# A change to a kernel

A Trainium2 kernel in Tile. Each change is traced through the code before it is run; then its result is given, and at the end why.

## The inputs

From the reference program:

~~~python
D_MODEL = 2048
BATCH = 1
SEQ = 256
DEPTH = 1
N_META = 16
N_HEADS = 8
N_KV_HEADS = 2
HEAD_DIM = 128
ATTN_WIDTH = N_HEADS * HEAD_DIM
KV_WIDTH = N_KV_HEADS * HEAD_DIM
N_IDX_HEADS = 16
IDX_DIM = 64
TOPK_MAX = 256
CONV_WIDTH = D_MODEL // 2
CONV_K = 3
D_FF = 5632
ROPE_THETA = 500000.0
ROT_DIV = 4
Q_BLOCK = 128
EPS = 1e-6
kernel_name = "hybrid_dsa_shortconv_macaron_block"
SPLITS = [ATTN_WIDTH, KV_WIDTH, KV_WIDTH, N_IDX_HEADS * IDX_DIM, IDX_DIM, N_IDX_HEADS,
          CONV_WIDTH, CONV_WIDTH, CONV_WIDTH, D_MODEL, D_MODEL]
IN_COLS = int(sum(SPLITS))
SPLIT_POINTS = [int(v) for v in np.cumsum(SPLITS)[:-1]]
_drawn_inputs = setup_inputs
def setup_inputs(seed: int = 0) -> dict:
    key = jax.random.key(seed)
    ks = jax.random.split(key, 20)
    f32 = jnp.float32
    def w(k, shape, fan_in):
        return jax.random.normal(k, shape, f32) * (fan_in ** -0.5)
    def gain(k, shape):
        return 1.0 + 0.02 * jax.random.normal(k, shape, f32)
    L = DEPTH
    return {
        "x": jax.random.normal(ks[0], (BATCH, SEQ, D_MODEL), f32),
        "meta_tokens": jax.random.normal(ks[1], (N_META, D_MODEL), f32),
        "ffn1_norm_g": gain(ks[2], (L, D_MODEL)),
        "ffn1_w_gate": w(ks[3], (L, D_MODEL, D_FF), D_MODEL),
        "ffn1_w_up": w(ks[4], (L, D_MODEL, D_FF), D_MODEL),
        "ffn1_w_down": w(ks[5], (L, D_FF, D_MODEL), D_FF),
        "mix_norm_g": gain(ks[6], (L, D_MODEL)),
        "w_in": w(ks[7], (L, D_MODEL, IN_COLS), D_MODEL),
        "q_norm_g": gain(ks[8], (L, HEAD_DIM)),
        "k_norm_g": gain(ks[9], (L, HEAD_DIM)),
        "conv_w": w(ks[10], (L, CONV_K, CONV_WIDTH), CONV_K),
        "conv_b": 0.01 * jax.random.normal(ks[11], (L, CONV_WIDTH), f32),
        "w_attn_branch": w(ks[12], (L, ATTN_WIDTH, D_MODEL), ATTN_WIDTH),
        "w_conv_branch": w(ks[13], (L, CONV_WIDTH, D_MODEL), CONV_WIDTH),
        "w_out": w(ks[14], (L, D_MODEL, D_MODEL), D_MODEL),
        "ffn2_norm_g": gain(ks[15], (L, D_MODEL)),
        "ffn2_w_gate": w(ks[16], (L, D_MODEL, D_FF), D_MODEL),
        "ffn2_w_up": w(ks[17], (L, D_MODEL, D_FF), D_MODEL),
        "ffn2_w_down": w(ks[18], (L, D_FF, D_MODEL), D_FF),
    }
def setup_inputs(seed=0):
    import zlib
    import numpy as np
    out = dict(_drawn_inputs(seed))
    spreads = {}
    factors = {'ffn1_norm_g': 4.243,
     'q_norm_g': 84.061,
     'k_norm_g': 27.85,
     'conv_b': 48.138,
     'ffn2_norm_g': 7.819}
    for name, (base, spread) in spreads.items():
        noise = np.random.default_rng([zlib.crc32(name.encode()), seed]).standard_normal(out[name].shape)
        drawn = base * np.exp(spread * noise) if base else spread * noise
        out[name] = __import__('jax').numpy.asarray(drawn.astype(out[name].dtype))
    for name, factor in factors.items():
        out[name] = (out[name] * factor).astype(out[name].dtype)
    return out
~~~

## The kernel

This version passes the check below. Parts that the changes do not touch are left out, as marked.

~~~python
from contextlib import ExitStack
import numpy as np
import concourse.bass as bass
import concourse.tile as tile
from concourse import mybir
from concourse._compat import with_exitstack
F32 = mybir.dt.float32
F32R = mybir.dt.float32r
AF = mybir.ActivationFunctionType
ALU = mybir.AluOpType
AX = mybir.AxisListType
P = 128
D = 2048
KD = D // P
FF = 5632
NF = FF // P
FHALF = NF // 2
GROUPS = 6, 5
SEQ = 256
META = 16
T = META + SEQ
H = 8
G = 2
HD = 128
HI = 16
DI = 64
CW = 1024
KC = CW // P
TOPK = 64
EPS = 1e-6
THETA = 500000.0
NEG = -3.0e38
GONE = -3.4e38
GONE_CUT = -3.2e38
SCALE = HD ** -0.5
TT = [(0, META), (META, P), (META + P, P)]
KT = [(0, P), (P, P), (2 * P, META)]
TAIL = P - META
SEEN = [META, META + P, T]
SIDE = [None, slice(0, META + P), slice(META + P, META + P + T)]
BOTH = META + P + T
NKW = DI + HI
SMALL = 3 * KD + 3 * KC + KC + 2 * HD
ROPE = 2 * 16 + 2 * 8
MM_BUFS = 4
RAW_BUFS = 3
SPLIT_BUFS = 4
AHEAD = 3
MORE = 0
MORE_RAW = 1
WARM = 4, 4, 1
LINE = 64
PITCH = 5 * LINE
LATER = LINE - META
SUB = 1024
HALF = 512
# ... lines 57 to 62 stand in the diff
JOBS_EVERY = 5
JOBS = 46
MID_JOBS = 10
MID_FROM = 3
MID_EVERY = 5
LATE_FROM = 4
LATE_EVERY = 6
DOWN_MIXED = {6: (6, 8, 9, 10), 5: (5, 6, 7)}
RAW = 2048
LAG = dict(
    spread=(0, 0, 1, 1), gather=(0, 0, 0), silu=(1, 1), times=(1,), turn=(1, 1), move=4, hi=(28, 33),
    lo=(28, 33), last_times=(1,), last_turn=(5, 5, 8, 10), last_split=12, half=(3, 3), drain=(2, 4, 3),
    act_combos=(4, 12, 19, 32), factors=(7, 10, 12), out=(1, 1, 5, 17), act_split=(9, 14, 25, 33),
# ... lines 76 to 89 stand in the diff
class Stream:
    def __init__(self, nc, raw_pool, split_pool):
        self.nc, self.raw_pool, self.split_pool = nc, raw_pool, split_pool
        self.loads, self.subs = [], []
        self.raw, self.ready = {}, {}
        self.n_loaded = self.n_split = self.at = 0
        self.blocks, self.waiting, self.steps = [], [], []
        self.first = []
        self.kept, self.done = 0, set()
        self.more, self.turn, self.ahead = [], 0, AHEAD
        self.more_raw, self.n_raw = [], 0
    def add(self, src, n, width, cuts=()):
        per = min(SUB // width, SUB // P)
        g = len(self.loads)
        self.loads.append((src, n * width, cuts))
        at = [0, *cuts, n] if cuts else [*range(0, n, per), n]
        for a, b in zip(at, at[1:]):
            view = lambda a=a, b=b: self.raw[g][:, a * width : b * width]
            self.subs.append((view, b - a, width, (g,) if b == n else ()))
    def add_part(self, name, src, made=None):
        def load(x):
            self.loads.append((x, x.shape[1], ()))
            return len(self.loads) - 1
        if name in "0A":
            self.own = load(src if name == "0" else src[:, HALF:]), name == "A" and load(made)
        g = self.own[name in "CD"]
        a, b = {"0": (0, 2), "1": (2, 4), "A": (0, 2), "B": (2, 3), "C": (0, 2), "D": (2, 4)}[name]
        self.subs.append((lambda: self.raw[g][:, a * HALF : b * HALF], b - a, HALF, (g,) if name in "1BD" else ()))
    def load_one(self, between=(), queues=()):
        src, n, cuts = self.loads[self.n_loaded]
        self.n_raw = (self.n_raw + 1) % (RAW_BUFS + len(self.more_raw))
        raw = self.more_raw[0] if self.more_raw and not self.n_raw else self.raw_pool.tile([P, RAW], F32, name="raw")
        at = [0, *(c * P for c in cuts), n]
        for a, b in zip(at, at[1:]):
            (queues.pop(0) if queues else self.nc.sync).dma_start(raw[:, a:b], src[:, a:b])
            if between:
                between.pop(0)()
        self.raw[self.n_loaded] = raw
        self.n_loaded += 1
    def load(self, upto, between=(), queues=()):
        between, queues = list(between), list(queues)
        while self.n_loaded < upto:
            self.load_one(between, queues)
    def fill(self):
        while self.n_loaded < min(len(self.loads), self.kept + RAW_BUFS + len(self.more_raw)):
            self.load_one()
    def split(self, upto):
        nc = self.nc
        while self.n_split < min(upto, len(self.subs)):
            view, kk, width, done = self.subs[self.n_split]
            self.fill()
            raw = view()
            n = kk * width
            hi, lo = self.place()
            nc.scalar.activation(hi[:, :n], raw, AF.Copy)
            nc.vector.tensor_sub(lo[:, :n], raw, hi[:, :n].bitcast(F32))
            self.ready[self.n_split] = [
                (hi[:, i * width : (i + 1) * width], lo[:, i * width : (i + 1) * width]) for i in range(kk)
            ]
            self.n_split += 1
            self.done.update(done)
            while self.kept in self.done:
                self.kept += 1
            self.fill()
    def place(self):
        if self.more:
            self.turn = (self.turn + 1) % (SPLIT_BUFS + len(self.more))
            if self.turn < len(self.more):
                return self.more[self.turn]
        return [self.split_pool.tile([P, SUB], F32R, name=n) for n in ("whi", "wlo")]
    def put(self, fn, slot):
        (self.waiting if slot % 2 else self.first).append((self.at + slot // 2, fn))
    def later(self, fn, lag=1, least=0):
        self.waiting.append((max(self.at + lag - 1, least), fn))
    def early(self, fn, lag=1, least=0):
        self.first.append((max(self.at + lag - 1, least), fn))
    def run(self, queue, upto):
        due = sorted((w for w in queue if w[0] <= upto), key=lambda w: w[0])
        queue[:] = [w for w in queue if w[0] > upto]
        for _, fn in due:
            fn()
    def next(self):
        if not self.blocks:
            self.run(self.first, self.at)
            if self.steps:
                self.steps.pop(0)()
            self.split(self.at + 1 + self.ahead)
            self.run(self.waiting, self.at)
            self.blocks = self.ready.pop(self.at)
            self.at += 1
        return self.blocks.pop(0)
    def rest(self):
        out, self.blocks = self.blocks, []
        return out
    def flush(self):
        while self.first or self.waiting:
            at = min(w[0] for w in self.first + self.waiting)
            self.run(self.first, at)
            self.run(self.waiting, at)
@with_exitstack
def tile_decoder_layer(
    ctx: ExitStack,
    tc: tile.TileContext,
    h_in: bass.AP,
    small_in: bass.AP,
    rope_in: bass.AP,
    cbias_in: bass.AP,
    ident_in: bass.AP,
    wgu1: bass.AP,
    wd1: bass.AP,
    wk: bass.AP,
    wkw: bass.AP,
    wv: bass.AP,
    wqi: bass.AP,
    wq: bass.AP,
    wcv: bass.AP,
    wgc: bass.AP,
    wga: bass.AP,
    wo: bass.AP,
    wgu2: bass.AP,
    wd2: bass.AP,
    out: bass.AP,
):
    nc = tc.nc
    const = ctx.enter_context(tc.tile_pool(name="const", bufs=1))
    raw_pool = ctx.enter_context(tc.tile_pool(name="rawp", bufs=RAW_BUFS))
    split_pool = ctx.enter_context(tc.tile_pool(name="splitp", bufs=SPLIT_BUFS))
    tmp = ctx.enter_context(tc.tile_pool(name="tmp", bufs=2))
    psum = ctx.enter_context(tc.tile_pool(name="psum", bufs=MM_BUFS, space=bass.MemoryType.PSUM))
    ctx.enter_context(tc.manual_schedule())
    st = Stream(nc, raw_pool, split_pool)
    def chunks(src, i0, i1, width=P):
        for i in range(i0, i1):
            st.add(src[i], RAW // width, width)
    st.add(wgu1[0], RAW // P, P, (4, 8, 12))
    st.add(wgu1[1], RAW // P, P, (4, 8))
    for c in range(2):
        chunks(wgu1, max(2, c * 2 * FHALF), (c + 1) * 2 * FHALF)
        chunks(wd1, c * FHALF, (c + 1) * FHALF)
    chunks(wk, 0, G)
    st.add(wkw, KD, NKW)
    chunks(wv, 0, G)
    chunks(wqi, 0, 8, 512)
    chunks(wq, 0, 8, 512)
    chunks(wcv, 0, 3 * KC)
    chunks(wgc, 0, KD * 3 // 2, 512)
    chunks(wga, 0, KD * 3 // 2, 512)
    chunks(wo, 0, KD, 512)
    gu = down = 0
    made = []
# ... lines 240 to 256 stand in the diff
    first = const.tile([P, KD + KD * T], F32, name="first")
    h = first[:, KD:].rearrange("p (k t) -> p k t", t=T)
    ht = [
        first[:, KD + 4 * T * i :][:, :1024].rearrange("p (j c) -> p j c", j=2) for i in (3, 0, 1, 2)
    ]
    act = const.tile([P, KD, 2, PITCH], F32R, name="act")
    few = const.tile([P, 4, T], F32, name="few")
    ssq, R, R2 = [few[:, 0], few[:, 1]], few[:, 2], few[:, 3]
    rcol = const.tile([P, 3, 32], F32, name="rcol")
    sums = const.tile([P, 4, 2], F32, name="sums")
    small = const.tile([P, SMALL], F32, name="small")
    rope = const.tile([P, 3, ROPE], F32, name="rope")
    cbias = const.tile([P, BOTH], F32, name="cbias")
    ident = const.tile([P, P], F32, name="ident")
    ones = const.tile([P, P], F32, name="ones")
    const.tile([P, 88], F32, name="fill")
    tmp.tile([P, 48], F32, name="fill", bufs=1)
    nc.gpsimd.memset(ones, 1.0)
    def nothing():
        pass
    def load_h(k0, k1):
        a, b = KD + k0 * T if k0 else 0, KD + k1 * T
        return lambda: nc.sync.dma_start(first[:, a:b], h_in[:, a:b])
    load_h(0, 1)()
    st.load(
        3,
        [load_h(1, 2), load_h(2, 4), nothing, load_h(4, 6), nothing, load_h(6, 10), nothing, load_h(10, 16)],
        [nc.scalar, nc.scalar],
    )
    nc.scalar.activation(rcol[:, 0, :6], ones[:, :6], AF.Copy)
    def tables():
        nc.sync.dma_start(small, small_in)
        nc.sync.dma_start(ident, ident_in)
        nc.sync.dma_start(rope, rope_in)
        nc.sync.dma_start(cbias, cbias_in)
    st.later(tables, 16)
    o = 3 * KD
    gains = [first[:, :KD]] + [small[:, i * KD : (i + 1) * KD] for i in (1, 2)]
    cw = small[:, o : o + 3 * KC].rearrange("p (c k) -> p c k", k=3)
    cb = small[:, o + 3 * KC : o + 4 * KC]
    gq = small[:, o + 4 * KC : o + 4 * KC + HD]
    gk = small[:, o + 4 * KC + HD : o + 4 * KC + 2 * HD]
    def mm_tile(name="mm"):
        return psum.tile([P, 512], F32, name=name, tag="mm")
    def aux_tile(name="aux"):
        return psum.tile([P, 2, 512], F32, name=name, tag="aux", bufs=2)
    warm = mm_tile("warm")
    for n in WARM:
        nc.tensor.matmul(
            warm[:, : n * P].rearrange("p (a t) -> p a t", t=P),
            ones, ones[:, None, :].to_broadcast([P, n, P]), start=True, stop=True,
        )
    def mac(ps, whi, wlo, xhi, xlo, first, last):
        nc.tensor.matmul(ps, whi, xhi, start=first, stop=False)
        nc.tensor.matmul(ps, whi, xlo, start=False, stop=False)
        nc.tensor.matmul(ps, wlo, xhi, start=False, stop=last)
    def fmajor(ps, xhi, xlo, n):
        for k in range(n):
            whi, wlo = st.next()
            mac(ps, whi, wlo, xhi(k), xlo(k), k == 0, k == n - 1)
    def pair(ps, whi, wlo, x, first, last):
        nc.tensor.matmul(ps.rearrange("p (a t) -> p a t", a=2), whi, x, start=first, stop=False)
        nc.tensor.matmul(ps[:, :SEQ], wlo, x[:, 0, :], start=False, stop=last)
    def paired(ps, x, n):
        for k in range(n):
            whi, wlo = st.next()
            pair(ps, whi, wlo, x(k), k == 0, k == n - 1)
    def tokens(ps_of, x, n):
        k = 0
        while k < n:
            blocks = [st.next()] + st.rest()
            for j, ps in ps_of.items():
                for i, (whi, wlo) in enumerate(blocks):
                    xhi, xlo = x(k + i, j, 0), x(k + i, j, 1)
                    nc.tensor.matmul(ps, xhi, whi, start=k + i == 0, stop=False)
                    nc.tensor.matmul(ps, xhi, wlo, start=False, stop=False)
                    nc.tensor.matmul(ps, xlo, whi, start=False, stop=k + i == n - 1)
            k += len(blocks)
    def trio(ps, x, w, first, last):
# ... lines 336 to 350 stand in the diff
            else:
                s1, s2, s3, s4 = (lambda part, q=q, i=i: mixed[i](q, part) for q in range(4))
                p1, p2, p3, p4 = (m[1], of(k, 1)), (c[1, 0], of(k + 1, 1)), (c[1, 1], s4), (c[2, 0], of(k + 1, 2))
# ... lines 354 to 360 stand in the diff
        for unit, last in plan:
            blocks = blocks + [st.next()] + st.rest()
            for ps, xx, b in unit:
                trio(ps, xx, blocks[b], id(ps) not in flat[:at], id(ps) not in flat[at + 1 :])
                at += 1
            blocks = [] if unit else blocks
            if last:
                after_mixed()
    def act_tokens(k, j, part):
        t0, n = TT[j]
        return act[:, k, part, LATER + t0 : LATER + t0 + n]
    def joined(out, ps):
        u = tmp.tile([P, T], F32, name="u", tag="sq")[:, :SEQ]
        nc.scalar.activation(u, ps[:, SEQ:], AF.Copy)
        nc.vector.tensor_add(out, ps[:, :SEQ], u)
    def add_to(x, ps, scale, pairs):
        n = x.shape[1]
        nc.vector.scalar_tensor_tensor(x, ps[:, :n], scale, x, op0=ALU.mult, op1=ALU.add)
        if pairs:
            u = tmp.tile([P, T], F32, name="u", tag="sq")[:, :SEQ]
            nc.scalar.activation(u, ps[:, SEQ:], AF.Copy, scale=scale)
            nc.vector.tensor_add(x, x, u)
    def split_into(hi, lo, src):
        nc.scalar.activation(hi, src, AF.Copy)
        nc.vector.tensor_sub(lo, src, hi.bitcast(F32))
    def parts(at):
        return (lambda k, c0=0, c1=T: act[:, k, 0, at + c0 : at + c1]), (
            lambda k, c0=0, c1=T: act[:, k, 1, at + c0 : at + c1]
        )
    def next_act(d, gain, c0, at, by_vector=False):
        x = h[:, d, c0:]
        g = gain[:, d : d + 1]
        hi, lo = (f(d, c0) for f in parts(at))
        if by_vector:
            nc.vector.tensor_scalar(hi, x, g, None, op0=ALU.mult)
        else:
            nc.scalar.activation(hi, x, AF.Copy, scale=g)
        nc.vector.scalar_tensor_tensor(lo, x, g, hi.bitcast(F32), op0=ALU.mult, op1=ALU.subtract)
    def square(d, c0):
        x = h[:, d, c0:]
        to = ssq[d % 2][:, c0:]
        sq = to if d < 2 else tmp.tile([P, T], F32, name="sq")[:, c0:]
        nc.scalar.activation(sq, x, AF.Square)
        if d > 1:
            nc.vector.tensor_add(to, to, sq)
    def rsqrt(dst, src, shape, scale, view=lambda x: x):
        n, m = shape
        v, y, z = (view(tmp.tile([P, T], F32, name=f"rs_{i}", bufs=1)[:n, :m]) for i in "vyz")
        def root():
            nc.vector.tensor_scalar(v, src, scale, EPS, op0=ALU.mult, op1=ALU.add)
            nc.scalar.activation(z, v, AF.Sqrt)
        def inverse():
            nc.vector.reciprocal(y, z)
            nc.vector.tensor_mul(z, y, y)
            nc.vector.tensor_mul(z, z, v)
            nc.vector.tensor_scalar(z, z, -0.5, 1.5, op0=ALU.mult, op1=ALU.add)
            nc.vector.tensor_mul(dst, y, z)
        return root, inverse
    def turned(dst, src, rows, cols):
        nc.vector.transpose(dst[rows * 32 : rows * 32 + 32], src[cols * 32 : cols * 32 + 32])
    def norm(row, lag, cols=False):
        box = {}
        def two(x):
            return x.rearrange("p (a t) -> p a t", a=2)
        def total():
            nc.vector.tensor_add(ssq[0], ssq[0], ssq[1])
        def across():
            for i in range(2):
                nc.tensor.matmul(row[:, i], ones, two(ssq[0])[:, i], start=True, stop=True)
            box[0] = rsqrt(two(R), row, (P, T), 1.0 / D, two)
        def inverse():
            box[0][1]()
# ... lines 433 to 450 left out
    def job(place, src, to, at, every, touch):
        box = {}
        def load():
# ... lines 454 to 456 left out
            nc.gpsimd.dma_start(box["x"], src)
        def sums(n):
            b12, b11, b22, b21 = (box["x"][:, i * HALF : (i + 1) * HALF] for i in range(4))
            to, a, b, op = (
                (b22, b22, b12, "sub"), (b12, b12, b11, "sub"), (b11, b22, b11, "add"), (b21, b21, b11, "sub")
            )[n]
            getattr(nc.vector, f"tensor_{op}")(to, a, b)
# ... lines 464 to 466 left out
        st.later(lambda: nc.gpsimd.dma_start(to, box["x"]), 1, at + every + 4)
    def ffn_features():
        n = T
        xhi, xlo = parts(LATER)
        with tc.tile_pool(name="ffn1", bufs=2, reuse_waits="tile") as fp:
# ... lines 472 to 483 left out
            for i, (src, to) in enumerate(made[:JOBS]):
                job(
                    lambda: fp.tile([P, RAW], F32, name="made", bufs=3), src, to,
# ... lines 487 to 534 left out
    def ffn_tokens():
        with ExitStack() as pools:
# ... lines 537 to 539 left out
            order_of = [*FIRST_MIXED, *(i for i in MIXED if i not in FIRST_MIXED)]
# ... lines 541 to 543 left out
            def known(key, x):
                assert key in written, key
                return x
            mixed = {
                i: lambda q, part, i=i: known(i, kept[i][q - 1][:, part] if q else halves[:, 2 * i, part, 1])
                for i in MIXED
# ... lines 550 to 553 left out
            st.more_raw = [fp.tile([P, RAW], F32, name="raws") for _ in range(MORE_RAW)]
# ... lines 555 to 564 left out
            def put(fns, slots):
                for fn, slot in zip(fns, slots, strict=True):
                    st.put(fn, slot)
            def combos(x, i, parts, key):
# ... lines 569 to 580 left out
                for part in parts:
                    n = part.shape[1]
                    out += halves_of(part[:, :, 0], part[:, :, 1], z[:, q : q + n])
# ... lines 584 to 607 left out
            def down_sum(g, n, i):
                def of(q, part):
                    if not q:
                        return known((g, i), middle[:, 2 * i, part, 1])
                    x = homes(g, n)
                    return known((g, i), x[q - 1][:, 0, part] if len(x) == 3 else x[0][:, q - 1, part])
# ... lines 614 to 617 left out
            root, inverse = rsqrt(rcol[:, 0, :2], sums[:, 0], (P, 2), 1.0 / D)
# ... lines 619 to 622 left out
            put((add_up, root, lambda: (inverse(), nc.scalar.activation(rcol[:, 1, :2], rcol[:, 0, :2], AF.Copy, scale=0.5), written.add("rcol"))), LAG["factors"])
            ends = u[:, 0::3]
            def spread(m):
                add = nc.vector.tensor_add
                return (
                    lambda: nc.scalar.activation(u[:, 1], m[1], AF.Copy),
                    lambda: add(u[:, 0], m[6], u[:, 1]),
                    lambda: add(u[:, 2], m[7], u[:, 0]),
                    lambda: add(ends, m[5][:, None, :].to_broadcast([P, 2, 512]), u[:, 0::2]),
                )
# ... lines 633 to 642 left out
            def silu():
                s = gate_of()
                return [
                    lambda j=j: nc.scalar.activation(s[:, j - 1], s[:, j - 1], AF.Silu, scale=known("rcol", rcol[:, 0, j - 1 : j]))
                    for j in (1, 2)
                ]
            def times():
                s = gate_of()
                return [lambda: nc.vector.tensor_mul(s, ends, s)]
            def turn_gated(box):
                s = gate_of()
                def one(j):
                    if j == 0:
                        box["x"] = fp.tile([P, 4, 2, P], F32, name="mt")
                    turn_block(box["x"], s, j)
                return [lambda j=j: one(j) for j in range(2)]
            def split_blocks(to, box):
                out = []
                for j in range(2):
                    x = lambda j=j: box["x"][:, :, j].rearrange("p r (f b) -> p f r b", f=4)
                    hi, lo = (to[:, :, i, j * P : (j + 1) * P].rearrange("p f (r b) -> p f r b", r=4) for i in range(2))
                    out += [
                        lambda x=x, hi=hi: nc.scalar.activation(hi, x(), AF.Copy),
                        lambda x=x, hi=hi, lo=lo: nc.vector.tensor_sub(lo, x(), hi.bitcast(F32)),
                    ]
                return out[::2], out[1::2]
            def split_last(to, m, f, g):
                split_into(to[:, :, 0], to[:, :, 1], m)
                written.update({("mid", g, f, 0), ("mid", g, f, 1)})
            turns = [0]
            def banks():
                sides = []
                for _ in range(2):
                    one, two = mm_tile("one"), mm_tile("two")
                    sides.append((aux_tile("three"), one, two))
                x, one, two = sides[turns[0] % 2]
                c = {(1, 0): x[:, 0], (2, 0): x[:, 1], (1, 1): one, (2, 1): two}
                y, six, seven = sides[1 - turns[0] % 2]
                turns[0] += 1
                return x, c, {1: y[:, 0], 5: y[:, 1], 6: six, 7: seven}
            def out_columns(d, j):
                queue = nc.gpsimd if st.n_loaded < len(st.loads) else (nc.sync, nc.scalar)[j - 1]
                queue.dma_start(out[j - 1, :, d * 512 : (d + 1) * 512], ht[d][:, j - 1])
            def half_to(to, x, j):
                scale = known("rcol", rcol[:, 1, j - 1 : j])
                nc.vector.scalar_tensor_tensor(to, x, scale, to, op0=ALU.mult, op1=ALU.add)
            def halves_to(to, x):
                for j in (1, 2):
                    half_to(to[:, j - 1], x[:, j - 1], j)
            def gather_down(d, x, c, last):
                if not last:
                    return [lambda: halves_to(ht[d], x)] + [
                        lambda j=j: half_to(ht[d + 1][:, j - 1], c[j, 1], j) for j in (1, 2)
                    ]
                def one(j, q):
                    half_to(ht[d + q][:, j - 1], c[j, q], j)
                    out_columns(d + q, j)
                return [lambda j=j, q=q: one(j, q) for j in (1, 2) for q in (0, 1)]
            def fifth(q, part):
                return known("fifth", below[:, 0, q - 1, part] if q else below[:, 1, 0, part])
            def put_last(i, slots, base):
                fns = act_combos(i)
                for fn, at in zip(fns, 5 * (slots[0],) + 8 * (slots[1],), strict=True):
                    (st.waiting if at % 2 else st.first).append((base + at // 2, fn))
            for g, n in enumerate(GROUPS):
                for f in range(n):
                    box = {}
                    x, c, m = banks()
                    if f == g == 0:
                        for i, *slots in zip(order_of, LAG["act_combos"], LAG["act_split"]):
                            if i in order_of[3:]:
                                st.put(lambda i=i, slots=slots, base=st.at: put_last(i, slots, base), LAG["factors"][-1] + 1)
                            else:
                                put(act_combos(i), 5 * (slots[0],) + 4 * (slots[1],))
                    now = {i: mixed[i] for i in (MIXED if f or g else FIRST_MIXED)}
                    if (g, f) in FIVE:
                        now[FIFTH] = fifth
                    if (g, f) == (g, 1 - g) and any(at[0] == g for at in FIVE):
# ... lines 721 to 727 stand in the diff
                    if f < n - 1:
                        put(times(), LAG["times"])
                        put(turn_gated(box), LAG["turn"])
                        st.put(lambda box=box: move_blocks(box["x"]), LAG["move"])
                        his, los = split_blocks(to, box)
                        for j in range(2):
                            st.put(his[j], LAG["hi"][j])
                            st.put(lambda lo=los[j], f=f, g=g, j=j: (lo(), written.add(("mid", g, f, j))), LAG["lo"][j])
                    else:
                        put(times(), LAG["last_times"])
                        def turn(r, box=box):
                            if r == 0:
                                box["m"] = fp.tile([P, 4, SEQ], F32, name="mt")
                            turn_columns(box["m"], gate_of(), r)
                        put([lambda r=r: turn(r) for r in range(4)], LAG["last_turn"])
                        st.put(lambda to=to, box=box, f=f, g=g: split_last(to, box["m"], f, g), LAG["last_split"])
                def middle_tokens(k, j, part, g=g):
                    return known(("mid", g, k // 4, j - 1), mid[:, k, part, (j - 1) * P : j * P])
                for q, (i, *slots) in enumerate(zip(DOWN_MIXED[n], LAG["below"], LAG["below_split"])):
                    fns = down_combos(g, q, i)
                    first = fns[0]
                    fns[0] = lambda first=first, i=i, g=g: ([known(("mid", g, i // 2, j), 0) for j in range(2)], first())
                    put(fns, 5 * (slots[0],) + (len(fns) - 5) * (slots[1],))
                for d in (0, 2):
                    x, c, m = banks()
                    every = (*DOWN_MIXED[n], *LAST_MORE)
                    now = {i: down_sum(g, every.index(i), i) for i in down_mixed(g, d)}
                    if g and d:
                        for i, *slots in zip(LAST_MORE, LAG["late_below"], LAG["late_split"]):
                            put(down_combos(g, every.index(i), i), 5 * (slots[0],) + 4 * (slots[1],))
# ... lines 758 to 764 stand in the diff
    def features(u):
        for d in ks[u]:
            next_act(d, gains[0], 0, LATER, d == 0)
    for u in range(len(ks)):
        if u <= AHEAD:
            features(u)
            st.split(u + 1)
        else:
            st.early(lambda u=u: features(u), u - AHEAD + 1)
    for d in range(KD):
        st.later(lambda d=d: square(d, 0), 5 + d * 7 // KD)
    ffn_features()
    late = {}
    with ExitStack() as mix:
        a_hi, a_lo = parts(LATER)
        mp = mix.enter_context(tc.tile_pool(name="mix", bufs=1, reuse_waits="tile"))
        small_pool = mix.enter_context(ExitStack())
        mw = small_pool.enter_context(tc.tile_pool(name="mixw", bufs=2, reuse_waits="tile"))
        zz = [mp.tile([P, 1024], F32, name=f"zz{j}", tag=f"zz{j}") for j in range(2)]
        qiT = mp.tile([P, 8, SEQ], F32, name="qiT", tag="tA")
        late_tiles = {}
# ... lines 786 to 793 stand in the diff
        nc.gpsimd.memset(vt[2], 0.0)
        keys = mp.tile([P, 3 * (META + T) + BOTH], F32, name="keys", tag="keys")
        kall = keys[:, : 3 * (META + T)].rearrange("p (g t) -> p g t", g=3)
        acc = keys[:, 3 * (META + T) :]
        zk = [mp.tile([P, G * HD + (NKW if j else HD)], F32, name=f"zk{j}") for j in range(3)]
        steps = st.steps
        def squares(ss, z, nh):
            for i in range(nh):
                junk = mw.tile([P, HD], F32, name="junk", bufs=1)[: z.shape[0]]
                nc.scalar.activation(junk, z[:, i, :], AF.Square, accum_out=ss[:, i : i + 1])
        def scaled(z, rr, nh, gain):
            for i in range(nh):
                nc.scalar.activation(z[:, i, :], z[:, i, :], AF.Copy, scale=rr[:, i : i + 1])
            nc.vector.tensor_mul(z, z, gain[:, None, :].to_broadcast([z.shape[0], nh, HD]))
        def rotation(z, j, rows, nh, half, at):
            cs = rope[:rows, j, at : at + half][:, None, :].to_broadcast([rows, nh, half])
            sn = rope[:rows, j, at + half : at + 2 * half][:, None, :].to_broadcast([rows, nh, half])
            x1, x2 = z[:, :, :half], z[:, :, half : 2 * half]
            t = mw.tile([P, 4, P], F32, name="rot", tag="rot", bufs=1)
            w = [t[:rows, i, : nh * half].rearrange("p (h d) -> p h d", d=half) for i in range(4)]
            def products():
                nc.vector.tensor_mul(w[0], x1, cs)
                nc.vector.tensor_mul(w[1], x2, sn)
                nc.vector.tensor_mul(w[2], x2, cs)
                nc.vector.tensor_mul(w[3], x1, sn)
            def sums():
                nc.vector.tensor_sub(x1, w[0], w[1])
                nc.vector.tensor_add(x2, w[2], w[3])
            return products, sums
        def rotate(*args):
            for fn in rotation(*args):
                fn()
        def take(dst, ps, j):
            n = TT[j][1]
            nc.scalar.activation(dst[:n], ps, AF.Copy, scale=rcol[:n, j, :1])
        ps = aux_tile("norm")
        norm(ps[:, 0, :T].rearrange("p (a t) -> p a t", a=2), 2, True)
        zf = {}
        def soft_tile(name):
            return mw.tile([P, 2, BOTH], F32, name=name, tag="soft")
        def visit(*fns):
            return lambda: [fn() for fn in fns]
        def keep(i, ps, rows):
            if i % 3 == 0:
                zf[i // 3] = soft_tile("zf").rearrange("p a t -> p (a t)")[:, : 3 * T].rearrange("p (i t) -> p i t", i=3)
            to = zf[i // 3][:rows, i % 3, :]
            if i < 3:
                nc.scalar.activation(to, ps[:rows, :T], AF.Copy)
            else:
                nc.vector.tensor_mul(to, ps[:, :T], R)
        for i, rows in enumerate((HD, HD, NKW, HD, HD)):
            ps = mm_tile("pkv")
            fmajor(ps[:rows, :T], a_hi, a_lo, KD)
            st.later(lambda i=i, ps=ps, rows=rows: keep(i, ps, rows))
        def kv_turn(j):
            px = aux_tile("pkv")
            for i, rows in enumerate((HD, HD, NKW, HD, HD)):
                c = (i % 3) * HD
                t0 = (TT[j], KT[j - 1])[i // 3][0]
                nc.tensor.transpose(
                    px[:, i // 3, c : c + rows], zf[i // 3][:rows, i % 3, t0 : t0 + P], ident[:rows, :rows]
                )
            st.later(
                lambda: (
                    take(zk[j], px[:, 0, : G * HD + NKW], j),
                    nc.scalar.activation(vt[j - 1], px[:, 1, : G * HD], AF.Copy),
                )
            )
        def few_turn():
            for q in range(4):
                n = 3 if q < DI // 32 else 2
                to = zk[0].rearrange("p (i c b) -> p c i b", c=4, b=32)[:, q, :n]
                turned(to, zf[0][:, :n, :32], 0, q)
                to = vt[2].rearrange("p (i c b) -> p c i b", c=4, b=32)[:, q]
                turned(to, zf[1][:, :G, T - 32 :], 0, q)
# ... lines 869 to 873 left out
        hss = mp.tile([P, 16], F32, name="hss")
        hrr = mp.tile([P, 16], F32, name="hrr")
# ... lines 876 to 896 left out
        def k_turn(j):
# ... lines 898 to 901 left out
            def after():
# ... lines 903 to 907 left out
            st.later(after)
# ... lines 909 to 917 left out
        for i in range(2):
            pi = {j: mm_tile(f"pi{j}") for j in (1, 2)}
            tokens(pi, act_tokens, KD)
# ... lines 921 to 944 left out
        def index(p, lag):
# ... lines 946 to 955 left out
            def after():
# ... lines 957 to 966 left out
            st.later(after, lag)
# ... lines 968 to 972 left out
        def mask():
# ... lines 974 to 976 left out
            for to, at, n in ((0, 0, c), (c, c + SEQ, META), (c + META, c, SEQ)):
                nc.vector.tensor_tensor(
                    acc[:, to : to + n], a[:, at : at + n], cbias[:, at : at + n], op=ALU.min
                )
        pw, pT = {}, {}
        def scores(p, lag):
# ... lines 983 to 994 left out
            def after():
# ... lines 996 to 1017 left out
            st.later(after, lag)
        def p_turn(p):
# ... lines 1020 to 1026 left out
            def after():
                tx = mp.tile([P, 2, 2, SEQ], F32, name=f"pTx{p}", tag=f"zz{p % 2}")
# ... lines 1029 to 1036 left out
            st.later(after)
        def values(p0):
            px = aux_tile("ppv")
            for i in range(2):
# ... lines 1041 to 1048 left out
                to = ys[:, 2 * p : 2 * p + 2]
                st.later(lambda to=to, ph=ph: split_into(to[:, :, 0, :], to[:, :, 1, :], ph), 1 + i)
        def place_q():
            late_tiles["qT"] = mp.tile([P, H, SEQ], F32, name="qT", tag="tB")
# ... lines 1053 to 1078 left out
        for i in range(2):
            pq = {j: mm_tile(f"pq{j}") for j in (1, 2)}
            tokens(pq, act_tokens, KD)
# ... lines 1082 to 1107 left out
        def conv_b(c, pb, y):
# ... lines 1109 to 1111 left out
            if c % 4 == 0:
                cs.append(mp.tile([P, KC // 2, 2, SEQ], F32R, name=f"cs{c // 4}", tag=f"c{c // 4}"))
            to = cs[c // 4][:, c % 4]
            split_into(to[:, 0, :], to[:, 1, :], y)
# ... lines 1116 to 1127 left out
        while steps:
# ... lines 1129 to 1131 left out
        def jobs_pool():
            small_pool.close()
            jobs.append(mix.enter_context(tc.tile_pool(name="jobs", bufs=2, reuse_waits="tile")))
        st.later(jobs_pool, 3)
        for i, (src, to) in enumerate(made[JOBS + MID_JOBS :]):
            job(
                lambda: jobs[0].tile([P, RAW], F32, name="made", bufs=2), src, to,
                st.at + LATE_FROM + i * LATE_EVERY, LATE_EVERY, i < 2,
            )
        m = [mp.tile([P, 2, 2, 512], F32, name=f"m{i}", tag=t) for i, t in enumerate(("tA", "tB"))]
        ms = {}
        def gate(pgt):
            sg = mp.tile([P, 2, 512], F32, name="sg", tag="vts")
# ... lines 1145 to 1150 left out
        places = [("c0",), ("c1",), ("zz0", "zz1"), ("tA",)]
        def attn_merge(g, pbr, sg):
# ... lines 1153 to 1155 left out
            mt = mp.tile([P, 4, SEQ], F32, name="mt", tag="keys")
# ... lines 1157 to 1160 left out
        def to_ms(g, mt):
            tags = places[g]
            n = 4 // len(tags)
            for i, tag in enumerate(tags):
                t = mp.tile([P, n, 2, SEQ], F32R, name=f"ms{4 * g + n * i}", tag=tag)
                split_into(t[:, :, 0], t[:, :, 1], mt[:, n * i : n * (i + 1)])
                ms.update({4 * g + n * i + k: t[:, k] for k in range(n)})
        def conv_out(k, j, part):
            return cs[k // 4][:, k % 4, part, (j - 1) * P : j * P]
        def attn_out(k, j, part):
            return ys[:, k, part, (j - 1) * P : j * P]
        spare = mp.tile([P, 2, 512], F32, name="spare", tag="zz0")
        def turn_h(g, r, q):
            src = h[:, 4 * g : 4 * g + 4, META:].rearrange("p f (j r b) -> p r j f b", j=2, r=4)[:, r]
            dst = (ht[g] if g else spare).rearrange("p j (f q b) -> p q j f b", f=4, q=4)[:, q]
            turned(dst, src, r, q)
        for g in range(4):
            for r in range(4):
                for q in (0, 2):
                    steps.append(lambda g=g, r=r, q=q: (turn_h(g, r, q), turn_h(g, r, q + 1)))
        steps.append(lambda: nc.scalar.activation(ht[0], spare, AF.Copy))
        for branch, merge in ((conv_out, conv_merge), (attn_out, attn_merge)):
            for g in range(4):
                box = {}
                pgt = {j: mm_tile(f"pgt{j}") for j in (1, 2)}
                tokens(pgt, act_tokens, KD)
# ... lines 1187 to 1196 left out
        late["junk"] = lambda: mp.tile([P, 512], F32, name="junk", tag="vts")
        late["x"] = lambda: mp.tile([P, 4, 2, P], F32, name="mx", tag="keys")
# ... lines 1199 to 1217 left out
        for g in range(4):
            box = {}
            po = {j: mm_tile(f"po{j}") for j in (1, 2)}
            tokens(po, lambda k, j, part: ms[k][:, part, (j - 1) * P : j * P], KD)
            st.put(lambda g=g, po=po, box=box: add_out(g, po, box), LAG["out"][0])
            st.put(lambda g=g, box=box: turn_out(g, box), LAG["out"][1])
            st.put(lambda box=box: move_blocks(box["x"]), LAG["out"][2])
            st.put(lambda g=g, box=box: to_act(g, box["x"]), LAG["out"][3])
# ... lines 1226 to 1233 left out
def _chunks(tiles):
    flat = np.ascontiguousarray(tiles.transpose(1, 0, 2)).reshape(P, -1, RAW)
# ... lines 1236 to 1243 left out
def _quads(a, b):
    k = a.shape[1] // 512
    a, b = (x.reshape(P, k // 2, 2, 512).transpose(1, 0, 2, 3) for x in (a, b))
    return np.stack([b[:, :, 0], a[:, :, 0], b[:, :, 1], a[:, :, 1]], 2).reshape(-1, P, RAW)
# ... lines 1248 to 1272 left out
def _layout(x, meta_tokens, ffn1_norm_g, ffn1_w_gate, ffn1_w_up, ffn1_w_down, mix_norm_g, w_in, q_norm_g,
# ... lines 1274 to 1296 left out
    widths = [H * HD, G * HD, G * HD, HI * DI, DI, HI, CW, CW, CW, D, D]
    at = np.concatenate([[0], np.cumsum(widths)])
# ... lines 1299 to 1309 left out
def kernel(**inputs):
# ... lines 1311 to 1315 left out
    for name in _INS:
        x = np.ascontiguousarray(laid[name])
        arrays[f"in_{name}_dram"] = x
        args.append(nc.dram_tensor(f"in_{name}_dram", x.shape, mybir.dt.from_np(x.dtype), kind="ExternalInput").ap())
    args.append(nc.dram_tensor("out_0_dram", (SEQ // P, P, D), F32, kind="ExternalOutput").ap())
# ... lines 1321 to 1324 left out
    return got.reshape(1, SEQ, D)
~~~

## The check

Each version is built for the chip and then run in the instruction-level simulator with its race detector on. The run must end, and the outputs must be finite and agree with the reference within bounds. A version can fail by a data race, a semaphore race, a deadlock, NaN or inf, wrong values, a read of memory that it has not written, or a refusal by the build. The simulator fills memory that was never written with NaN and refuses most reads of bytes that still belong to an earlier tile. Tile gives a tile its slot at its first write; tiles of one tag take their slots in the order in which the code first writes them, while other ready work may be reordered; a deadlock over slots is found when the kernel is built. The race detector takes semaphore waits and drains, with what follows from them, as order. Queue order serves between TensorE's matmuls and transposes, except in the row-tile case below; on another engine it does not order a compute instruction's write after an earlier compute instruction's read, whatever the distance. It also counts as data races, when nothing orders them, two engines on one PSUM bank and 32-partition quadrant, reads included; two matmuls from different row tiles of one tiling mode into one bank and quadrant; and two Pool instructions in which different Q7 cores both read or both write the same 16 partitions, the cores being counted from each operand's start partition. A wait on an engine's compute instruction covers its earlier compute instructions. Most reads of SBUF or PSUM bytes last written under another tensor's name are refused, padding included.

## Change 1, to the kernel above

~~~diff
--- before.py
+++ after.py
@@ -57,6 +57,7 @@
 MIXED = 1, 3, 5, 6
 FIRST_MIXED = 5,
 FIFTH = 4
+CHUNKS = 0, 1, 3, 2, 4, 5, 6, 7
 FIVE = (*((0, f) for f in range(1, GROUPS[0])), *((1, f) for f in range(GROUPS[1])))
 LAST_MORE = 3, 4
 JOBS_FROM = 24
@@ -76,14 +77,13 @@
     below=(12, 17, 22, 30, 34), below_split=(15, 20, 30, 34, 35), fifth=(5, 5, 7, 7, 9, 11, 11, 13, 13), late_below=(0, 5),
     late_split=(0, 6),
 )
-def order(n, mixed):
-    out, i = [], 0
-    while i < n:
+def order(chunks, mixed):
+    out = []
+    for i in chunks:
         if i not in mixed:
             out += [(i, "0"), (i, "1")]
         else:
             out += [(i, x) for x in "ABCD"]
-        i += 1
     return out
 def down_mixed(g, d):
     return sorted((*DOWN_MIXED[GROUPS[g]], *(LAST_MORE if g and d else ())))
@@ -240,17 +240,17 @@
     scratch = ctx.enter_context(tc.tile_pool(name="scratch", bufs=1, space=bass.MemoryType.DRAM))
     for g, n in enumerate(GROUPS):
         for f in range(n):
-            now = sorted((*MIXED, *(FIFTH,) * ((g, f) in FIVE))) if gu else FIRST_MIXED
+            now = [i for i in CHUNKS if i in MIXED or (i == FIFTH and (g, f) in FIVE)] if gu else FIRST_MIXED
             sums = {i: scratch.tile([P, RAW], F32, name=f"made{gu + i}") for i in now}
             made += [(wgu2[gu + i], x) for i, x in sums.items()]
-            for i, name in order(8, now):
+            for i, name in order(CHUNKS, now):
                 st.add_part(name, wgu2[gu + i], sums.get(i))
             gu += 8
         for d in (0, 2):
             now = down_mixed(g, d)
             sums = {i: scratch.tile([P, RAW], F32, name=f"sums{down + i}") for i in now}
             made += [(wd2[down + i], x) for i, x in sums.items()]
-            for i, name in order(2 * n, now):
+            for i, name in order(range(2 * n), now):
                 st.add_part(name, wd2[down + i], sums.get(i))
             down += 2 * n
     const.tile([P, 16], F32, name="lead")
@@ -336,15 +336,16 @@
         nc.tensor.matmul(ps, x(0), w[0], start=first, stop=False)
         nc.tensor.matmul(ps, x(0), w[1], start=False, stop=False)
         nc.tensor.matmul(ps, x(1), w[0], start=False, stop=last)
-    def quads(c, m, x, mixed, n, after_mixed, tail=False):
+    def quads(c, m, x, mixed, chunks, after_mixed, tail=False):
         def of(k, j):
             return lambda part: x(k, j, part)
         plan, joined = [], []
-        for i, name in order(n, mixed):
+        last_mixed = [i for i in chunks if i in mixed][-1]
+        for i, name in order(chunks, mixed):
             k = 2 * i
             if name in "01":
                 unit = [(c[j, q], of(k + int(name), j), 1 - q) for j in (1, 2) for q in (1, 0)]
-                if tail and i == n - 1:
+                if tail and i == chunks[-1]:
                     unit = [] if name == "0" else [
                         (c[j, q], of(k + u, j), 2 * u + 1 - q) for j in (1, 2) for q in range(2) for u in range(2)
                     ]
@@ -354,7 +355,7 @@
                 p5, p6, p7 = (m[5], s1), (m[6], s2), (m[7], s3)
                 unit = dict(A=(p1, p3), B=(p2,), C=(p5, p6), D=(p7, p4))
                 unit = [(*p, b) for b, p in enumerate(unit[name])]
-            plan.append((unit, i == max(mixed) and name == "D"))
+            plan.append((unit, i == last_mixed and name == "D"))
         flat = [id(p[0]) for unit, _ in plan for p in unit]
         at = 0
         blocks = []
@@ -721,7 +722,7 @@
                         written.discard("fifth")
                         fns = combos(halves, FIFTH, [below[:, 1, :1], below[:, 0]], "fifth")
                         put(fns, LAG["fifth"])
-                    quads(c, m, lambda k, j, part: known(("act", k // 4), act_tokens(k, j, part)), now, 8, lambda m=m: put(spread(m), LAG["spread"]))
+                    quads(c, m, lambda k, j, part: known(("act", k // 4), act_tokens(k, j, part)), now, CHUNKS, lambda m=m: put(spread(m), LAG["spread"]))
                     put(gather(x, c), LAG["gather"])
                     put(silu(), LAG["silu"])
                     to = mid[:, 4 * f : 4 * f + 4]
@@ -758,7 +759,7 @@
                     def after(m=m, d=d):
                         put(spread(m), LAG["spread"])
                         put([lambda q=q: halves_to(ht[d + q], ends if q else u[:, 1:3]) for q in range(2)], LAG["half"])
-                    quads(c, m, middle_tokens, now, 2 * n, after, g and d)
+                    quads(c, m, middle_tokens, now, range(2 * n), after, g and d)
                     put(gather_down(d, x, c, g == 1), LAG["drain"] if not g else 4 * (0,))
             st.flush()
     ks = [(k,) for k in range(6)] + [(k, k + 1) for k in range(6, KD, 2)]
@@ -786,8 +787,8 @@
         ys = mp.tile([P, H, 2, SEQ], F32R, name="ys")
         for i, (src, to) in enumerate(made[JOBS : JOBS + MID_JOBS]):
             job(
-                lambda i=i: mp.tile([P, RAW], F32, name="made", tag=("c1", "tB")[i % 2]), src, to,
-                st.at + MID_FROM + i * MID_EVERY, MID_EVERY, i < 2,
+                lambda i=i: mp.tile([P, RAW], F32, name="made", tag=("tB", "c1")[i % 2 if i < 8 else 1]), src, to,
+                st.at + MID_FROM + (i + max(i - 8, 0)) * MID_EVERY, MID_EVERY, i < 2,
             )
         vts = mp.tile([P, 4, G * HD], F32, name="vts", tag="vts")
         vt = [vts[:, j] for j in range(3)]
~~~

### Trace

**Step 1. Hunks in the diff's order.**
- Constants: `CHUNKS = 0, 1, 3, 2, 4, 5, 6, 7` is added.
- `order(n, mixed)` becomes `order(chunks, mixed)` and walks an iterable.
- Stream building: `now` and `order` follow `CHUNKS` for `wgu2`, and `range(2 * n)` for `wd2`. This touches the load list, the sub list, the scratch tiles and `made`.
- `quads`: it takes `chunks`. The tail test uses `chunks[-1]`, and `last_mixed` replaces `max(mixed)`. This touches matmul order and PSUM start/stop flags.
- Two call sites: `CHUNKS` and `range(2 * n)`.
- Mid jobs: tags change from `("c1", "tB")[i % 2]` to `("tB", "c1")[i % 2 if i < 8 else 1]`, and the start gains `max(i - 8, 0)`. This touches slots `c1` and `tB` of pool `mp`, which has `bufs=1`.

**Step 2. Does the weight stream still match its consumer?** The producer emits `order(CHUNKS, now)`. For `gu == 0`, `now` is `(5,)`; afterwards it is 1, 3, 5, 6, plus 4 when `(g, f) in FIVE`. The consumer uses `FIRST_MIXED` for the first block, then `MIXED` plus `FIFTH` under the same test. Both walk 0, 1, 3, 2, 4, 5, 6, 7. A later block with five mixed chunks gives 0: two subs, 1: four, 3: four, 2: two, then 4, 5, 6 at four each and 7 at two. That is 26 on both sides. In `quads`, `k = 2 * i` is computed from the chunk itself, so chunk 3 still reads `act` blocks 6 and 7. Weights and activations stay paired.

**Step 3. Does `made` change order, so that a job lands on another destination?** Filtering `CHUNKS` by {1, 3, 4, 5, 6} gives 1, 3, 4, 5, 6, because 2 is never mixed. That equals the old sorted list. The count is 1 + 25 + 8 + 25 + 3 + 5 = 67, so ffn1 takes 46, mid takes 10 and late takes 11, as before. The `sums` dict is keyed by `i`, so `sums.get(i)` returns the right scratch tile.

**Step 4. Flags, tail and `last_mixed`.** `flat` holds the ids in the new plan order, so start and stop fall on the true first and last matmul of each bank. `last_mixed` is 5 in the first block and 6 later, and 6 still follows 5 and 3. For the down calls, `range` supports `chunks[-1]` = 2n − 1, and the ascending filter ends in the old maximum. The `tail` branch is unchanged. First writes of the PSUM tiles come from chunk 0 (`c[1,1]`, `c[1,0]`, `c[2,1]`, `c[2,0]`) and then from chunk 1 (`m[1]`, `m[5]`, `m[6]`, `m[7]`). In the first block the `m` writes come from chunk 5. Chunks 0, 1 and 5 keep their places, so slot order in tags `mm` and `aux` is the same. Every partial sum has its own bank, so no group's start clears another's written-bits, which is the hazard the Trainium skill's page "PSUM — Partial Sum Buffer" describes.

**Step 5. Is chunk 3's combination written before its earlier use?** The first block is 7·2 + 4 = 18 subs. `order_of` is 5, 1, 3, 6, so chunk 3 has slots 19 and 25, which are positions 9 and 12 after the base. In the second block chunk 3 now starts at 18 + 2 + 4 = 24 instead of 26. That is well after 12, so its combination is emitted in time. Chunk 4 still has 12 subs before it in its block, and the last `fifth` slot, 13, falls at position 6. Both are in time.

**Step 6. Mid jobs, run by hand.** Let s be `st.at` at that line, with `MID_FROM = 3` and `MID_EVERY = 5`.
- i = 0: `tB`, at s+3. i = 1: `c1`, at s+8.
- i = 2: `tB`, s+13. i = 3: `c1`, s+18.
- i = 6: `tB`, s+33. i = 7: `c1`, s+38.
- i = 8: index 1, so `c1`; the added term is 0, so s+3+40 = s+43.
- i = 9: `c1`; the added term is 1, so s+3+50 = s+53.

The end of each job is printed: `st.later(lambda: nc.gpsimd.dma_start(to, box["x"]), 1, at + every + 4)`, which is nine positions after `at`. In the old code one tag came back every ten positions (job 0 on s+3 to s+12, job 2 from s+13), so each job's store was emitted before the next load of its tag. In the new code job 7 holds `c1` from s+38 until its store at s+47, while job 8 claims `c1` from s+43.

**Step 7. Is job 8's load really emitted at its `at`?** The lines that queue `load` and `sums` are left out. Only a load queued at least four positions after `at` would miss the overlap. `later` takes the position as `least`, and the store lies at `every + 4`, so the printed shape points to a load at `at` with four `sums` around `at + every` to `at + every + 3`. That puts job 8's load near s+43, beside job 7's first sum and four positions before job 7's store.

**Step 8. What does the second claim wait for?** Pool `mp` has `bufs=1`, so `c1` is one slot. Job 8's first write is `nc.gpsimd.dma_start(box["x"], src)`, and it needs job 7's tile released. That release depends on all of the tile's accessors, the last being the store issued by `nc.gpsimd` at s+47. The kernel runs under `tc.manual_schedule()`, and both DMAs go through the Pool queue. If that queue keeps the written order, the load stands in front of the store and waits for it, while the store cannot issue behind the load. That is a cycle over a slot, found at build. If ready work may pass the blocked load, job 7's sums and store go first and the cycle dissolves, because nothing in job 7 needs job 8.

**Step 9. The remaining claims on these tags.** Job 9 starts at s+53, after job 8's store at s+52, so that pair is clear. The delay spaces 8 from 9 but leaves 7 to 8 at five. `tB` ends at s+42 with job 6, earlier than before (s+57), so `qT` only gains room. For `c1`, kv takes 10 subs, qi 16 and q 16, so conv begins near s+42. At six subs a step, c = 4 begins near s+66, after job 9's store at s+62. `touch` for i < 2 still covers the first job of each tag.

**Step 10. Weighing.** The chunk reorder closes everywhere: stream, flags, combinations and scratch order agree. The one fault is job 8 taking the single `c1` slot while job 7 still has accesses to be emitted on the same Pool queue. Tile's slot waits rule out stale data or a race there, so the outcome is either a slot deadlock at build or, if the store is let past the load, a clean run. Manual scheduling makes the deadlock the likelier, and that is the forecast.

Verdict before the run: it deadlocks (chance of passing: 32 in 100).

### Result

The version deadlocked.

~~~text
DeadlockException: Deadlock detected!
Tile made_10169 (needed by I-10170, InstDMACopy from kernel.py::458) is waiting for a slot of tag 'c1' of pool 'mix' (bufs=1); all of that tag's slots are held by made_10022.
Tile raw_10436 (needed by I-10437, InstDMACopy from kernel.py::124) is waiting for a slot of tag 'raw' (without tag= or offset=, a tile's tag is its name) of pool 'rawp' (bufs=3); all of that tag's slots are held by raw_10218, raw_10296, raw_10361.
If the tiles on a line above must be live at the same time, raise bufs= for their tag or give some of them another tag.
  line 1322, in kernel: with tile.TileContext(nc) as tc:
~~~

## Trying a fix

Step 8 found it: likely made_10169 is job 8's tile and made_10022 job 7's, both on tag 'c1' with bufs=1. The raw_10436 line, with three held 'rawp' slots, is likely its consequence. Delaying job 8 past job 7's store keeps `tB` free early.

~~~diff
--- before.py
+++ after.py
@@ -789,5 +789,5 @@
             job(
                 lambda i=i: mp.tile([P, RAW], F32, name="made", tag=("tB", "c1")[i % 2 if i < 8 else 1]), src, to,
-                st.at + MID_FROM + (i + max(i - 8, 0)) * MID_EVERY, MID_EVERY, i < 2,
+                st.at + MID_FROM + (i + max(i - 7, 0)) * MID_EVERY, MID_EVERY, i < 2,
             )
         vts = mp.tile([P, 4, G * HD], F32, name="vts", tag="vts")
~~~

Job 8 moves to s+48, after job 7's store at s+47; job 9 moves to s+58, after job 8's store at s+57. The risk is the next claim on `c1`: job 9 now stores at s+67, while convolution step 4 spans about s+66 to s+71 and needs at least one two-sub product before `conv_b`. That margin is narrow and rests partly on left-out lines, but likely holds. Chance of passing: 82 in 100.

The patched version passed the check.

The run confirms the order for the check; it was not run on a chip. The `raw` line did not return, so reading it as a consequence fits. The patch cures the fault: jobs 8 and 9 start five positions later and the rest of the change stays. The forecast's margin for `conv_b` rested on left-out lines. Another place, not run, would be the tag: job 8 on `tB` with the start times of change 1, at the price of holding that slot until s+52.

## Why change 1 failed

A slot of a `bufs=1` tag can be claimed again only when its holder's last access is done. If that access stands behind the claim on the same queue, in written order, neither can go. The release rule is Tile's; that `tc.manual_schedule()` keeps the written order is what the runs bear out. Before the change, alternating tags gave ten positions between claims of one tag, against nine from start to store; the change left five between jobs 7 and 8 on `c1`.

On a chip. The build stops while the instructions are being ordered, so no program exists and nothing reaches a chip.

The trace in hindsight. Steps 6 to 8 decided it, and they hold. Step 7 rested on left-out lines for the load's position, and step 8 left open whether ready work might pass the blocked load. The message settles the second in effect: the load waits and the build gives up. The trace did not foresee the `raw` line. Its other checks, on the `CHUNKS` order, agree with the patched version, which keeps that order and passes.

To carry over. When a change gives consecutive jobs the same one-slot tag under a manual schedule, compute each job's last access position and the next job's first write position; the claim must be emitted after every access of the holder that sits on the claim's own queue, and no access on another queue may need work that stands behind the claim.
